# A change to a kernel

A Trainium2 kernel in raw Bass. Each change is traced through the code before it is run; then its result is given, and at the end why.

## The inputs

From the reference program:

~~~python
D_MODEL = 1024
BATCH = 1
SEQ = 512
DEPTH = 2
DEC_BATCH = 1
DEC_SEQ = 64
PAST_LEN = 128
CHUNK = 64
N_PAR_LAYERS = (DEPTH + 1) // 2
N_GM_LAYERS = DEPTH // 2
POOL_WINDOWS = (2, 4, 8, 16)
POOL_GROUPS = 4
POOL_GROUP_DIM = D_MODEL // 8
POOL_WIDTH = POOL_GROUPS * POOL_GROUP_DIM
POOL_STATE = max(POOL_WINDOWS) - 1
N_HEADS = 8
HEAD_DIM = D_MODEL // 16
N_KV_HEADS = 4
Q_PER_KV = N_HEADS // N_KV_HEADS
ATT_WIDTH = N_HEADS * HEAD_DIM
N_IDX_HEADS = 8
IDX_DIM = 64
TOPK_MAX = 256
Q_BLOCK = 128
ROPE_THETA = 500000.0
MIX_WIDTH = POOL_WIDTH + ATT_WIDTH
GM_CHUNK = 128
GM_HALF = D_MODEL
GM_GROUPS = 8
GM_GROUP_DIM = GM_HALF // GM_GROUPS
N_EXPERT_GROUPS = 4
EXPERTS_PER_GROUP = 8
N_EXPERTS = N_EXPERT_GROUPS * EXPERTS_PER_GROUP
TOPK_IN_GROUP = 2
D_EXPERT = D_MODEL // 4
MOE_BLOCK = 128
RMS_EPS = 1e-6
LN_EPS = 1e-5
kernel_name = "hybrid_pool_dsa_gmlp_hmoe_stream_step"
~~~

The reference program's inputs, by name, type and shape:

~~~text
x_prompt: float32 [1, 512, 1024]
x_sample: float32 [1, 64, 1024]
cache_k: float32 [1, 1, 128, 4, 64]
cache_v: float32 [1, 1, 128, 4, 64]
cache_idx_k: float32 [1, 1, 128, 64]
state_pool: float32 [1, 1, 15, 512]
norm_mix: float32 [2, 1024]
norm_ffn: float32 [2, 1024]
norm_final: float32 [1024]
par_w_in: float32 [1, 1024, 2120]
par_pool_w: float32 [1, 4, 128, 128]
par_pool_scale: float32 [1, 512]
par_w_out: float32 [1, 1024, 1024]
gm_w_in: float32 [1, 1024, 2048]
gm_ln_g: float32 [1, 1024]
gm_ln_b: float32 [1, 1024]
gm_ws: float32 [1, 8, 128, 128]
gm_bs: float32 [1, 8, 128]
gm_w_out: float32 [1, 1024, 1024]
moe_router_group: float32 [2, 1024, 4]
moe_router_expert: float32 [2, 1024, 32]
moe_w_gate: float32 [2, 32, 1024, 256]
moe_w_up: float32 [2, 32, 1024, 256]
moe_w_down: float32 [2, 32, 256, 1024]
~~~

## The kernel

This version passes the check below. Parts that the changes do not touch are left out, as marked.

~~~python
from contextlib import ExitStack
import numpy as np
import concourse.bass as bass
from concourse import mybir
F32 = mybir.dt.float32
F32R = mybir.dt.float32r
BF16 = mybir.dt.bfloat16
I32 = mybir.dt.int32
U32 = mybir.dt.uint32
ALU = mybir.AluOpType
ACT = mybir.ActivationFunctionType
AX = mybir.AxisListType
P = 128
D = 1024
C = D // P
TP, TS = 512, 64
T = TP + TS
PAST = 128
ROWS = [P] * (TP // P) + [TS]
T0 = [P * j for j in range(len(ROWS))]
NT = len(ROWS)
# ... lines 22 to 39 left out
COLUMN = list(range(AFTER)) + [PAIRS] + list(range(AFTER, PAIRS))
# ... lines 41 to 92 left out
def build(nc, a, out):
    es = ExitStack()
    with es:
        sb = lambda name, shape, dt=F32: es.enter_context(nc.sbuf_tensor(name, shape, dt))
        sem = lambda name: es.enter_context(nc.semaphore(name))
        ps = [es.enter_context(nc.psum_tensor(f"bank{i}", [P, 512], F32)) for i in range(8)]
        dram = lambda name, shape, dt=F32: nc.dram_tensor(name, shape, dt, kind="Internal").ap()
        h_rows = [dram(f"h_rows{l}", [T, D]) for l in range(2)]
        y_rows = [dram(f"y_rows{l}", [2 * T, D]) for l in range(2)]
        x = sb("x", [P, NT, D])
# ... lines 103 to 107 left out
        mid = sb("mid", [P, 7168])
        dw_at = place()
        dw = sb("dw", [P, 2, C, 512])
        gain = sb("gain", [P, D])
# ... lines 112 to 115 left out
        st = sb("st", [P, 64])
        eps = sb("eps", [P, 3])
# ... lines 118 to 120 left out
        gates = sb("gates", [P, NT, 2])
# ... lines 122 to 130 left out
        at = [0]
        def cut(mem, n):
            v = mem[:, at[0]:at[0] + n]
            at[0] += n
            return v
        qiT = cut(ring, 4 * T).rearrange("p (a t) -> p a t", a=4)
        kiT = cut(ring, TP)
        kiTs = cut(ring, PAST + TS)
        kic = cut(ring, 64)
        kdi = cut(ring, 256).rearrange("p (b n) -> p b n", b=2)
        rl = cut(ring, 4096).rearrange("p (a n) -> p a n", a=8)
        kdc = rl[:, 6:8, :].rearrange("p a n -> p (a n)")[:, 0:640].rearrange("p (a n) -> p a n", a=5)
        assert at[0] <= 8192
        at[0] = 8192
        R = cut(ring, NT * QKV).rearrange("p (j n) -> p j n", j=NT)
        qT = cut(ring, 4 * T).rearrange("p (a t) -> p a t", a=4)
        kT = cut(ring, NKV * TP).rearrange("p (a t) -> p a t", a=NKV)
        kTs = cut(ring, NKV * (PAST + TS)).rearrange("p (a t) -> p a t", a=NKV)
        index = cut(ring, NT * TP).rearrange("p (j n) -> p j n", j=NT)
        vc = cut(ring, 256)
        assert at[0] <= 24576
        wgu = [ring[:, 12288 * b:12288 * b + 8192].rearrange("p (e w c n) -> p e w c n", e=2, w=2, c=C) for b in range(2)]
        wgu.append(dw[:, :, :, :].rearrange("p e c n -> p (e c n)").rearrange("p (e w c n) -> p e w c n", e=2, w=2, c=C))
        wdn = [ring[:, 12288 * b + 8192:12288 * b + 12288].rearrange("p (e c n) -> p e c n", e=2, c=2) for b in range(2)]
        wdn.append(hT[:, :, :].rearrange("p c t -> p (c t)")[:, 0:4096].rearrange("p (e c n) -> p e c n", e=2, c=2))
        ut = mid[:, 0:2 * T].rearrange("p (b n) -> p b n", b=2)
        um = mid[:, 2 * T:3 * T]
        lng, lnb = ring[:, 20480:21504], ring[:, 21504:22528]
        wsr = ring[:, 22528:23552].rearrange("p (g n) -> p g n", g=8)
# ... lines 160 to 165 stand in the diff
        kd = mid[:, 5120:6144].rearrange("p (b a n) -> p b a n", b=2, a=4)
        hTn = mid[:, 5120:6144].rearrange("p (c t) -> p c t", c=C)
        junk = mid[:, 6144:6656].bitcast(BF16)
        hT4 = mid[:, 6656:7168].rearrange("p (c t) -> p c t", c=C)
        ckr = mid[:, 2048:2304]
        dT = mid[:, 0:4 * T].rearrange("p (g t) -> p g t", g=NG)
        line = mid[:, 2304:2304 + NG * LINE].rearrange("p (g t) -> p g t", g=NG)
        ta, tb = mid[:, 4728:4728 + LINE], mid[:, 4728 + LINE:4728 + 2 * LINE]
        pool_out = [ta[:, 0:PW_], tb[:, 0:PW_]]
        heads_in = [[R[:, j, lo + P * g:lo + P * (g + 1)] for lo in (OQI, OQ) for g in range(4)] for j in range(NT)]
        rt = mid[:, 6144:6528].rearrange("p (a n) -> p a n", a=4)
        pw = mid[:, 6528:7040].rearrange("p (g n) -> p g n", g=NG)
        sp15 = sb("sp15", [HIST, 512])
        xg = hr
        xT = mid[:, 2048:4096].rearrange("p (b c n) -> p b c n", b=2, c=C)
        yb = mid[:, 4096:6144].rearrange("p (b n) -> p b n", b=2)
        sg, hh = mid[:, 6144:6400], mid[:, 6400:6656]
        hhT = mid[:, 6656:7168].rearrange("p (b c n) -> p b c n", b=2, c=2)
        cb = ring[:, 10240:20480].rearrange("p (j k n) -> p j k n", j=NT, k=2)
        v = mid[:, 2048:7168].rearrange("p (j n) -> p j n", j=NT)
        hTf = ring[:, 0:C * T].rearrange("p (c t) -> p c t", c=C)
        rounded = lambda name, shape, at: nc.alloc_sbuf_tensor_at(name, shape, F32R, offset=at)
        hTl = rounded("hT_low", [P, C, T], ring_at)
        hTh = rounded("hT_high", [P, C, T], hT_at)
        dwl = rounded("dw_low", [P, 2, C, 512], dw_at)
        high = [rounded(f"dw_high{i}", [P, C, 512], ring_at + 4 * lo) for i, lo in enumerate((4608, 8704))] * 3
        gTh = rounded("gated_high", [P, C, T], ring_at + 4 * 12800)
        gTl = rounded("gated_low", [P, C, T], ring_at + 4 * 17408)
        rq = mid[:, 2048:6144]
# ... lines 195 to 239 left out
        s_cache, s_gain, s_wr = sem("cache_loaded"), sem("gain_loaded"), sem("router_loaded")
# ... lines 241 to 243 left out
        s_ssq, s_h, s_tp, s_ht = sem("squares"), sem("rows_normed"), sem("rows_turned"), sem("hT_written")
        s_eps = sem("eps_set")
        s_gx, s_rt4, s_rc4 = sem("last_rows_by_gain"), sem("last_rows_turned"), sem("last_rows_copied")
# ... lines 247 to 250 left out
        s_res = sem("residual_added")
# ... lines 252 to 263 left out
        s_ge, s_gat = sem("gate_exp"), sem("gates")
# ... lines 265 to 270 left out
        s_lg3, s_lgc, s_root4, s_xt1 = (sem("logits_of_three_tiles"), sem("three_tiles_logits_copied"), sem("last_root"),
# ... lines 272 to 285 left out
        s_cl = [sem(f"y_loaded{j}") for j in range(NT)]
# ... lines 287 to 302 left out
        UNIT = {t: n for n, t in enumerate(t for t in tasks if t[0] not in ("turn", "index"))}
# ... lines 304 to 317 left out
        def _(sp):
# ... lines 319 to 334 left out
            def load_gain(n):
                src = [a["norm_mix"][0], a["norm_ffn"][0], a["norm_mix"][1], a["norm_ffn"][1], a["norm_final"]][n]
                if n:
                    sp.wait_ge(s_h, NT * n)
                sp.dma_start(gain[:, :], src.partition_broadcast(P)).then_inc(s_gain, 16)
# ... lines 340 to 344 left out
            def weights(w, l, e, dst, signal):
                sp.dma_start(dst, a[w][l, bass.ds(e, 1)].rearrange("e (p c) n -> p (e c) n", c=C)).then_inc(signal, 16)
# ... lines 347 to 350 left out
            def downs(l, es_, dst, signal):
                for k in range(2):
                    sp.dma_start(dst[:, k], a["moe_w_down"][l, bass.ds(es_[k], 1)]
                                 .rearrange("e (p c) n -> p (e c) n", c=2)).then_inc(signal, 16)
            def store_rows(n, l, tiles=range(NT)):
                for j in tiles:
                    sp.wait_ge(s_h, NT * n + j + 1)
                    sp.dma_start(h_rows[l][T0[j]:T0[j] + ROWS[j], :], row(n, j)[0:ROWS[j], :]).then_inc(s_hst[j % 2], 16)
            def experts(l):
# ... lines 360 to 369 left out
                sp.wait_ge(s_ord, l + 1)
                fill(3, 0, 1)
                for i in range(4, 8):
                    fill(i, i % 3, i - 2)
                with sp.Fori(4, AFTER // 2) as r:
                    fill(2 * r, 0, 2 * r - 1)
                    fill(2 * r + 1, 1, 2 * r)
                fill(AFTER, 0, AFTER - 1)
                for i in range(AFTER + 1, PAIRS):
                    fill(i, i % 2, i)
                if l == 0:
                    dense(7)
                sp.wait_ge(s_ovf, l + 1)
                npairs = sp.value_load(ovf[0:1, NOV + 1:NOV + 2], min_val=0, max_val=NOV // 2)
                with sp.If(npairs > 0):
                    with sp.Fori(0, npairs) as m:
                        sp.wait_ge(o_d[l], m + 1)
                        es_ = [sp.value_load(ovf[0:1, bass.ds(2 * m + k, 1)], min_val=0, max_val=NE - 1) for k in range(2)]
                        for k, e in enumerate(es_):
                            weights("moe_w_gate", l, e, wgu[0][:, k, 0], o_wga[l])
                        for k, e in enumerate(es_):
                            weights("moe_w_up", l, e, wgu[0][:, k, 1], o_wgu[l])
                        for k, e in enumerate(es_):
                            sp.dma_start(wdn[0][:, k], a["moe_w_down"][l, bass.ds(e, 1)]
                                         .rearrange("e (p c) n -> p (e c) n", c=2)).then_inc(o_wd[l], 16)
                with sp.Else():
                    pass
            def third_pair(l, k):
                sp.wait_ge(s_dwf, 6 * (l + 1) + 1 - k)
# ... lines 399 to 405 stand in the diff
            load_gain(0)
            sp.dma_start(con[:, :], a["con"]).then_inc(s_con, 16)
            sp.dma_start(x[:, 1, :], a["x_prompt"][0, P:2 * P, :]).then_inc(s_xl[1], 16)
            dense(0)
            for j in range(2, 4):
                sp.dma_start(x[:, j, :], a["x_prompt"][0, P * j:P * j + P, :]).then_inc(s_xl[j], 16)
            sp.dma_start(x[0:TS, 4, :], a["x_sample"][0]).then_inc(s_xl[4], 16)
            sp.dma_start(kic, a["cache_idx_k"][0, 0]).then_inc(s_cache, 16)
            sp.dma_start(ckr, a["cache_k"][0, 0].rearrange("s h d -> s (h d)")).then_inc(s_cache, 16)
            sp.dma_start(vc, a["cache_v"][0, 0].rearrange("s h d -> s (h d)")).then_inc(s_cache, 16)
            sp.dma_start(sp15[:, :], a["state_pool"][0, 0]).then_inc(s_cache, 16)
            dense(1)
            sp.dma_start(pscale[:, :], a["par_pool_scale"][0].rearrange("(g p) -> p g", p=P), allow_slow_non_contiguous=True).then_inc(s_small, 16)
            load_router(0)
            sp.wait_ge(s_ssq, NT)
            sp.dma_start(pw[:, :, :], a["par_pool_w"][0].rearrange("g c d -> c g d")).then_inc(s_pwl, 16)
            load_gain(1)
            for q in range(2, 5):
                dense(q)
            sp.wait_ge(s_pev, UNIT["state", 1] + 1)
            for k in range(2):
                sp.dma_start(out[5 + 4 * k][0, 0], pool_out[k][0:HIST, :]).then_inc(s_poo, 16)
            dense(5)
            sp.wait_ge(s_ia, 4 * NIH)
            gate_ups(0, (0, 1), 0)
            dense(6)
            downs(0, (4, 5), wdn[2], s_wd[2])
            sp.wait_ge(s_rope, 2 * NT)
            for o, lo, w in ((2, OK_, 256), (3, OV, 256), (4, OKI, 64)):
                dst = out[o][0, 0] if o == 4 else out[o][0, 0].rearrange("t h d -> t (h d)")
                sp.dma_start(dst.rearrange("(j p) n -> p j n", p=P), R[:, 0:4, lo:lo + w]).then_inc(s_kvo, 16)
                dst = out[o + 4][0, 0] if o == 4 else out[o + 4][0, 0].rearrange("t h d -> t (h d)")
                sp.dma_start(dst, R[0:TS, 4, lo:lo + w]).then_inc(s_kvo, 16)
# ... lines 439 to 454 left out
            combine(0)
            dense(8)
            for b in range(2):
                sp.dma_start(*((lng, a["gm_ln_g"][0].partition_broadcast(P)) if b else
                               (lnb, a["gm_ln_b"][0].partition_broadcast(P)))).then_inc(s_gml, 16)
            sp.dma_start(wsr, a["gm_ws"][0].rearrange("g t s -> t g s")).then_inc(s_gml, 16)
            load_router(1)
            load_gain(3)
            dense(9)
            sp.wait_ge(s_wst, 1)
            sp.dma_start(gbT, a["gm_bs"][0].partition_broadcast(P)).then_inc(s_gbt, 16)
            dense(10)
            sp.wait_ge(s_ln, NT)
            sp.dma_start(out[10][0, 0], v[0:TS, 4, :]).then_inc(s_gvo, 16)
            dense(11)
            dense(12)
            gate_ups(1, (0, 1), 0, (0,))
            downs(1, (4, 5), wdn[2], s_wd[2])
            third_pair(1, 1)
            gate_ups(1, (0, 1), 0, (1,))
            store_rows(3, 1, range(0, 3))
            sp.wait_ge(s_dwf, 13)
            downs(1, (0, 1), wdn[0], s_wd[0])
            store_rows(3, 1, range(3, 4))
            gate_ups(1, (2, 3), 1, (0,))
            store_rows(3, 1, range(4, NT))
            gate_ups(1, (2, 3), 1, (1,))
            for b in range(2):
                sp.wait_ge(s_xg[b], 16 * FILLED[b] + 16)
            third_pair(1, 0)
            downs(1, (2, 3), wdn[1], s_wd[1])
# ... lines 486 to 493 stand in the diff
            sp.wait_ge(s_hst[1], 16 * 6)
            sp.wait_ge(s_gvo, 16)
            sp.wait_ge(s_poo, 16 * 2)
        @block.gpsimd
        def _(pool):
            done = [0]
            def link(ins):
                done[0] += 1
                ins.then_inc(s_pc, 1)
                pool.wait_ge(s_pc, done[0])
            pool.memset(st[:, 18:46], 1.0).then_inc(s_eps, 1)
# ... lines 505 to 510 stand in the diff
            pool.wait_ge(s_pev, UNIT["pool", 7] + 1)
            pool.wait_ge(s_pz, 1)
            pool.wait_ge(s_te, 1)
            for g in range(NG):
                src, w = line[:, g, :], 1
                for i in range(g + 1):
                    dst = (ta, tb)[i % 2]
                    w *= 2
                    link(pool.tensor_tensor(dst[:, w - 1:LINE], src[:, w - 1:LINE], src[:, w - 1 - w // 2:LINE - w // 2], ALU.add))
                    src = dst
                dst = (ta, tb)[(g + 1) % 2]
                pool.tensor_tensor(dst[:, XP0:XP0 + 16], src[:, XP0:XP0 + 16], c_("rcnt", NG)[:, g, :], ALU.mult)
                link(pool.tensor_scalar(dst[:, XP0 + 16:LINE], src[:, XP0 + 16:LINE], 1.0 / w, None, ALU.mult))
                pool.tensor_tensor(dT[:, g, 0:TP], dst[:, XP0:XP0 + TP], line[:, g, XP0:XP0 + TP], ALU.subtract)
                link(pool.tensor_tensor(dT[:, g, TP:T], dst[:, XS0:LINE], line[:, g, XS0:LINE], ALU.subtract))
                pool.nop().then_inc(s_dt, 1)
            def carry(signal, to, before):
                pool.wait_ge(signal, before)
                pool.tensor_tensor(cell[:, to:to + 1], cell[:, 4:5], cell[:, 5:6], ALU.add).then_inc(signal, 1)
            def gather(l, n, b, signal):
                pool.indirect_dma_start(xg[:, b, :], None, h_rows[l], bass.IndirectOffsetOnAxis(ap=tab[:, n, 0:1], axis=0),
                                        bounds_check=T - 1, oob_is_err=False).then_inc(signal, 16)
            def scatter(l, i, b):
                pool.wait_ge(s_yea, i + 1 + STEPS * l)
                pool.wait_ge(s_yed, i + 1 + STEPS * l)
                pool.indirect_dma_start(y_rows[l], bass.IndirectOffsetOnAxis(ap=tab[:, COLUMN[i], 1:2], axis=0), yb[:, b, :], None,
                                        bounds_check=2 * T - 1, oob_is_err=False).then_inc(s_sc[b], 16)
            def weights_low(q):
                for k in range(2):
                    pool.wait_ge(s_hi, 2 * (q - 7) + k + 1)
                    part = dw[:, q % 2, 4 * k:4 * k + 4, :]
                    pool.tensor_tensor(dwl[:, q % 2, 4 * k:4 * k + 4, :], part, high[q - 7][:, 4 * k:4 * k + 4, :].bitcast(F32),
                                       ALU.subtract).then_inc(s_lo, 1)
            def hT_low(j, written, before):
                pool.wait_ge(written, before + j + 1)
                cols = slice(T0[j], T0[j] + ROWS[j])
                pool.tensor_tensor(hTl[:, :, cols], hTf[:, :, cols], hTh[:, :, cols].bitcast(F32), ALU.subtract).then_inc(s_hl, 1)
            for l in range(2):
# ... lines 549 to 568 left out
                    pool.tensor_tensor(cell[:, 2 * l + 1:2 * l + 2], cell[:, 4:5], cell[:, 5:6], ALU.add).then_inc(o_cry[l], 1)
                    pool.wait_ge(s_sc[1], 16 * FILLED[1] * (l + 1))
                    pool.nop().then_inc(o_fr[l], 1)
                    with pool.Fori(0, npairs) as m:
                        pool.wait_ge(o_t[l], m + 1)
                        carry(o_cry[l], 2 * l + 1, 7 * m + 1)
                        pool.tensor_copy(gix[:, :], tab[:, bass.ds(m + STEPS + 1, 1), :].rearrange("p a v -> p (a v)")).then_inc(o_cry[l], 1)
                        carry(o_cry[l], 2 * l + 1, 7 * m + 3)
                        pool.indirect_dma_start(xg[:, 1, :], None, h_rows[l], bass.IndirectOffsetOnAxis(ap=gix[:, 0:1], axis=0),
                                                bounds_check=T - 1, oob_is_err=False).then_inc(o_xg[l], 16)
                        pool.wait_ge(o_y[l], 2 * m + 2)
                        carry(o_cry[l], 2 * l + 1, 7 * m + 4)
                        pool.tensor_copy(six[:, :], tab[:, bass.ds(m + STEPS, 1), :].rearrange("p a v -> p (a v)")).then_inc(o_cry[l], 1)
                        carry(o_cry[l], 2 * l + 1, 7 * m + 6)
                        pool.indirect_dma_start(y_rows[l], bass.IndirectOffsetOnAxis(ap=six[:, 1:2], axis=0), yb[:, 1, :], None,
                                                bounds_check=2 * T - 1, oob_is_err=False).then_inc(o_sc[l], 16)
                        pool.wait_ge(o_sc[l], 16 * m + 16)
                        pool.wait_ge(o_xg[l], 16 * m + 32)
                        carry(o_cry[l], 2 * l + 1, 7 * m + 7)
                        pool.nop().then_inc(o_fr[l], 1)
                with pool.Else():
                    pass
                for b in range(2):
                    pool.wait_ge(s_sc[b], 16 * FILLED[b] * (l + 1))
                pool.wait_ge(o_xg[l], 16)
                pool.nop().then_inc(s_moe[l], 1)
                if l == 0:
                    for j in range(NT):
                        hT_low(j, s_ht, TURNS[2])
# ... lines 598 to 603 stand in the diff
                return act.activation(dst, src, ACT.Copy, scale=scale)
            def split(q):
                act.wait_ge(s_dw[q % 2], 16 * (q // 2 + 1))
                if q == 8:
                    act.wait_ge(s_res, 15)
                elif q > 8:
                    act.wait_ge(s_dwf, q - 1)
                for k in range(2):
                    copy(high[q - 7][:, 4 * k:4 * k + 4, :], dw[:, q % 2, 4 * k:4 * k + 4, :]).then_inc(s_hi, 1)
            def turned(j, dsts, low=None, at=None):
                low = 2 * (j % 2) if low is None else low
                at = T0[j] if at is None else at
                for dst in dsts:
                    for k in range(2):
                        ins = copy(dst[:, 4 * k:4 * k + 4, at:at + ROWS[j]],
                                   ps[low + k][:, :].rearrange("p (c t) -> p c t", c=4)[:, :, 0:ROWS[j]])
                return ins
            def square(n, j, before):
                if n == 0:
                    act.wait_ge(s_xl[j], 16)
                else:
                    act.wait_ge(s_res, before)
                act.activation(junk[0:ROWS[j], :], x[0:ROWS[j], j, :], ACT.Square, scale=D ** -0.5,
                               accum_out=st[0:ROWS[j], j:j + 1]).then_inc(s_ssq, 1)
                act.wait_ge(s_ssq, NT * n + j + 1)
                act.activation(st[0:ROWS[j], 5 + j:6 + j], st[0:ROWS[j], j:j + 1], ACT.Sqrt, bias=eps[0:ROWS[j], 0:1]).then_inc(s_rs, 1)
            def hT_copy(n, j, low=None):
                act.wait_ge(s_tp, TURNS[n] + j + 1)
                if n in (1, 3):
# ... lines 633 to 638 left out
            def last_copy(l, hf):
                act.wait_ge(s_rt4, 2 * l + hf + 1)
                copy(hT4[:, 4 * hf:4 * hf + 4, :], ps[hf][:, :].rearrange("p (c t) -> p c t", c=4)[:, :, 0:TS]).then_inc(s_rc4, 1)
            def last_rows(l):
                act.wait_ge(s_root4, l + 1)
                copy(row(2 * l + 1, 4)[0:TS, :], row(2 * l + 1, 4)[0:TS, :], st[0:TS, 18:19]).then_inc(s_h, 1)
            def norm(n):
                before = lambda j: [0, 10, 15, 25, 30][n] - NT + j + 1
                ahead = n % 2 == 0
                if ahead:
                    square(n, 0, before(0))
                for j in range(NT):
                    if n == 3 and j == NT - 1:
                        last_copy(1, 0)
                    if not ahead:
                        square(n, j, before(j))
                    elif j + 1 < NT:
                        square(n, j + 1, before(j + 1))
                        if n == 2 and j + 1 == NT - 1:
                            split(8)
                    if n == 3 and j == NT - 1:
                        last_copy(1, 1)
                        last_rows(1)
                    elif n < 4:
                        hT_copy(n, j)
            act.wait_ge(s_eps, 3)
            act.activation(eps[:, 2:3], eps[:, 0:1], ACT.Sqrt)
            norm(0)
            def proj_copy(q, j):
# ... lines 668 to 670 left out
                if ROWS[j] == P:
                    copy(R[:, j, order(q):order(q) + QC], acc[:, 0:QC]).then_inc(s_pev, 1)
                else:
                    h = QC // 2
                    copy(R[0:TS, j, order(q):order(q) + h], acc[0:TS, 0:h])
                    copy(R[0:TS, j, order(q) + h:order(q) + QC], acc[TS:P, 0:h]).then_inc(s_pev, 1)
            def heads_turned(j):
# ... lines 678 to 680 left out
                copy(qT[:, :, T0[j]:T0[j] + ROWS[j]], b0[:, :, 0:ROWS[j]], -SCALE)
                dst = kT[:, :, T0[j]:T0[j] + P] if j < 4 else kTs[:, :, PAST:PAST + TS]
                copy(dst, b1[:, :, 0:ROWS[j]]).then_inc(s_te, 1)
            for task in tasks:
                if task[0] == "proj":
                    proj_copy(task[1], task[2])
                elif task[0] == "pool":
# ... lines 688 to 691 left out
                    if m % 2 == 0:
                        copy(line[:, g, XP0:XP0 + HALF], acc[:, 0:HALF]).then_inc(s_pev, 1)
                    else:
                        copy(line[:, g, XP0 + HALF:XP0 + TP], acc[:, 0:TP - HALF])
                        copy(line[:, g, XS0:LINE], acc[:, TP - HALF:HALF]).then_inc(s_pev, 1)
                elif task[0] == "state":
# ... lines 698 to 700 left out
                    copy(pool_out[task[1]][0:HIST, :], unit_bank(n)[0:HIST, :]).then_inc(s_pev, 1)
                elif task[0] == "map":
# ... lines 703 to 706 left out
                    if g < NG:
                        copy(R[:, 0:4, OQI + P * g:OQI + P * (g + 1)], acc[:, :].rearrange("p (j t) -> p j t", j=4),
                             pscale[:, g:g + 1]).then_inc(s_pev, 1)
                    else:
                        for k in range(NG):
                            ins = copy(heads_in[4][k][:, 0:TS], acc[:, TS * k:TS * (k + 1)], pscale[:, k:k + 1])
                        ins.then_inc(s_pev, 1)
                elif task[0] == "turn":
# ... lines 715 to 721 left out
                    if i == 0:
                        copy(kiTs[:, 0:PAST], b0[:, 0, :])
                        copy(line[:, :, XS0 - HIST:XS0], ps[0][:, 128:192].rearrange("p (g n) -> p g n", g=4)[:, :, 0:HIST])
                        copy(kTs[:, :, 0:PAST], b1).then_inc(s_te, 1)
                    else:
                        j = i - 1
                        copy(qiT[:, :, T0[j]:T0[j] + ROWS[j]], b0[:, :, 0:ROWS[j]])
                        dst = kiT[:, T0[j]:T0[j] + P] if j < 4 else kiTs[:, PAST:PAST + TS]
                        copy(dst, b1[:, 0, 0:ROWS[j]]).then_inc(s_te, 1)
# ... lines 731 to 738 left out
            def exp(u):
# ... lines 740 to 742 left out
                act.activation(sm[0:r, u % 4, 0:n], sm[0:r, u % 4, 0:n], ACT.Exp, bias=st[0:r, 20 + u % 4:21 + u % 4],
                               scale=-1.0, accum_out=st[0:r, 10 + u % 4:11 + u % 4]).then_inc(s_ex, 1)
            def probsT(u):
# ... lines 746 to 751 left out
                src, dst = (z.rearrange("p (c n) -> p c n", c=4) for z in (ps[u % 2][:, :], pT[:, u % 2, :]))
                if b < 4:
                    copy(dst[:, 0:b + 1, :], src[:, 0:b + 1, :]).then_inc(s_pte, 1)
                else:
                    copy(dst[:, 0, 0:TS], src[:, 0, 0:TS])
                    copy(dst[0:TS, 1, 0:TS], src[0:TS, 1, 0:TS]).then_inc(s_pte, 1)
            def heads(g):
                b, k = g // NKV, g % NKV
                act.wait_ge(s_pv, 2 * g + 2)
                copy(heads_in[b][4 + k][:, 0:ROWS[b]], ps[4][:, 0:ROWS[b]]).then_inc(s_oe, 1)
            exp(0)
            exp(1)
            for g in range(NP2):
# ... lines 765 to 774 left out
                if g >= 8:
                    j = g // 4 - 2
                    if g % 4 == 0:
                        square(1, j, 2 * j + 2)
                    elif g % 4 == 2:
                        hT_copy(1, j, 0)
            act.activation(eps[:, 2:3], eps[:, 0:1], ACT.Sqrt)
            square(1, 3, 8)
            hT_copy(1, 3, 2)
            last_copy(0, 0)
            square(1, 4, 10)
            last_copy(0, 1)
            last_rows(0)
            def experts(l):
# ... lines 789 to 791 left out
                def turned(i, b, first=False, halves=2):
# ... lines 793 to 795 left out
                    for k in range(halves):
                        ins = copy(xT[:, b, 4 * k:4 * k + 4, :], ps[k][:, :].rearrange("p (c t) -> p c t", c=4))
                    ins.then_inc(s_xte, 1)
                def rest(i, b, g, first=False, last=False):
# ... lines 800 to 808 left out
                    copy(yb[:, b, 512:1024], ps[7][:, :]).then_inc(s_yea, 1)
# ... lines 810 to 819 left out
                with act.If(npairs > 0):
                    with act.Fori(0, npairs) as m:
                        act.wait_ge(o_t[l], m + 1)
                        for k in range(2):
                            ins = copy(xT[:, 1, 4 * k:4 * k + 4, :], ps[k][:, :].rearrange("p (c t) -> p c t", c=4))
# ... lines 825 to 829 left out
                        copy(yb[:, 1, 512:1024], ps[7][:, :]).then_inc(o_y[l], 1)
# ... lines 831 to 833 left out
            act.activation(eps[:, 2:3], eps[:, 0:1], ACT.Sqrt)
            split(7)
            norm(2)
            for n in range(2 * NT):
                j = n % NT
                if n == NT + 1:
                    split(9)
                act.wait_ge(s_gps, n + 1)
                act.activation(v[0:ROWS[j], j, (n // NT) * 512:(n // NT + 1) * 512], ps[4 + n % 4][0:ROWS[j], :],
                               ACT.Gelu_apprx_tanh).then_inc(s_gev, 1)
            def v_roots():
                act.wait_ge(s_va, NT)
                act.activation(st[:, 46:51], st[:, 37:46:2], ACT.Sqrt, bias=eps[:, 1:2]).then_inc(s_vr, 1)
            def u_gelu(n):
                act.wait_ge(s_gps, 2 * NT + n + 1)
                if n >= 2:
                    act.wait_ge(s_gtl, n - 1)
                for k in range(2):
                    ins = act.activation(ut[:, n % 2, k * HALF:(k + 1) * HALF], ps[u_bank(n) + k][:, 0:HALF], ACT.Gelu_apprx_tanh)
                ins.then_inc(s_gev, 1)
            def gated_high(n):
                act.wait_ge(s_gu, n + 1)
                copy(gTh[:, n, :], ut[:, n % 2, :]).then_inc(s_gth, 1)
            v_roots()
            u_gelu(0)
            for n in range(C):
                if n + 1 < C:
                    u_gelu(n + 1)
                gated_high(n)
                if n in (0, 4):
                    split(10 + n // 4)
            split(12)
# ... lines 866 to 873 stand in the diff
            def link(ins):
                done[0] += 1
                ins.then_inc(s_dc, 1)
                dve.wait_ge(s_dc, done[0])
            def inverse_root(r, square, root, e, dst):
                link(dve.reciprocal(dst, root))
                link(dve.scalar_tensor_tensor(st[0:r, 60:61], square, e, dst, ALU.add, ALU.mult))
                link(dve.tensor_scalar(st[0:r, 60:61], st[0:r, 60:61], dst, 3.0, ALU.mult, ALU.subtract))
                link(dve.scalar_tensor_tensor(dst, st[0:r, 60:61], -0.5, dst, ALU.mult, ALU.mult))
            def norm_tile(n, j):
                r = ROWS[j]
                dve.wait_ge(s_rs, NT * n + j + 1)
                inverse_root(r, st[0:r, j:j + 1], st[0:r, 5 + j:6 + j], 1e-6, st[0:r, 14 + j:15 + j])
                if n in (1, 3) and j == NT - 1:
                    dve.nop().then_inc(s_root4, 1)
                    return
                if j >= 2 and n < 4:
                    dve.wait_ge(s_tp, TURNS[n] + j - 1)
                if j >= 2 and n in (1, 3):
                    dve.wait_ge(s_hst[j % 2], 16 * ((3 - j % 2) * (n // 2) + j // 2))
                dve.scalar_tensor_tensor(row(n, j)[0:r, :], x[0:r, j, :], st[0:r, 14 + j:15 + j], gain[0:r, :],
                                         ALU.mult, ALU.mult).then_inc(s_h, 1)
            def last_by_gain(n, hf):
                cols = slice(hf * 512, hf * 512 + 512)
                if hf == 0:
                    dve.wait_ge(s_tp, TURNS[n] + 3)
                    dve.wait_ge(s_hst[0], 16 * (3 * (n // 2) + 2))
                dve.wait_ge(s_res, (9 + hf, 20 + 5 * hf)[n // 2])
                dve.tensor_tensor(row(n, 4)[0:TS, cols], x[0:TS, 4, cols], gain[0:TS, cols], ALU.mult).then_inc(s_gx, 1)
            def norm(n, first):
                first(0)
                dve.wait_ge(s_gain, 16 * (n + 1))
                for j in range(NT):
                    if j + 1 < NT:
                        first(j + 1)
                    norm_tile(n, j)
            def rope(j, lo, nh, dup, dst_n):
# ... lines 911 to 920 left out
                dve.tensor_tensor(x1, t[0], t[1], ALU.subtract)
# ... lines 922 to 928 left out
            norm(0, lambda j: None)
# ... lines 930 to 981 left out
            def masked(u):
# ... lines 983 to 991 left out
                dve.tensor_tensor_reduce(sm[0:r, u % 4, 0:n], ps[2 + u % 2][0:r, 0:n], index[0:r, b, 0:n], 1.0, 3.0e38,
                                         ALU.add, ALU.min, st[0:r, 20 + u % 4:21 + u % 4]).then_inc(s_sm, 1)
            def normed(u):
# ... lines 995 to 997 left out
                link(dve.reciprocal(st[0:r, 56 + u % 2:57 + u % 2], st[0:r, 10 + u % 4:11 + u % 4]))
                dve.tensor_scalar(sm[0:r, u % 4, 0:n], sm[0:r, u % 4, 0:n], st[0:r, 56 + u % 2:57 + u % 2], None,
                                  ALU.mult).then_inc(s_pr, 1)
            def tile_add(n):
# ... lines 1002 to 1006 left out
                if r == P:
                    dve.tensor_tensor(xs, xs, acc[0:r, :], ALU.add).then_inc(s_res, 1)
                else:
                    dve.tensor_tensor(xs[:, 0:256], xs[:, 0:256], acc[0:r, 0:256], ALU.add)
                    dve.tensor_tensor(xs[:, 256:512], xs[:, 256:512], acc[r:P, 0:256], ALU.add).then_inc(s_res, 1)
            def choose(lo, hi):
# ... lines 1013 to 1016 left out
                link(dve.tensor_tensor(lg4, lg4, mg[:, t, :].to_broadcast([P, n, NGRP]), ALU.subtract))
# ... lines 1018 to 1028 left out
                dve.tensor_tensor(gdf[:, t, 0:1], me[:, t, 1:2], me[:, t, 0:1], ALU.subtract)
# ... lines 1030 to 1043 left out
            for g in range(NP2):
# ... lines 1045 to 1051 left out
                elif g == 4:
                    dve.wait_ge(s_pev, NPRE)
                    dve.memset(ps[6][64:P, 144:180], 0.0).then_inc(s_lz, 1)
                    dve.wait_ge(s_gain, 32)
# ... lines 1056 to 1069 left out
            def dense_out(k):
                dve.wait_ge(s_gev, 2 * NT + C)
                dve.memset(ps[4][64:P, 144:180], 0.0).then_inc(s_lz, 1)
                dve.wait_ge(s_gain, 16 * (2 * k + 2))
                for n in range(2 * NT):
# ... lines 1075 to 1078 left out
                    dve.tensor_tensor(xs, xs, out_bank(n)[0:r, :], ALU.add).then_inc(s_res, 1)
# ... lines 1080 to 1086 left out
            def route(l):
# ... lines 1088 to 1090 left out
                link(dve.tensor_scalar(ls[:, 4, :], logit_bank[l][:, 144:180], st[:, 18:19], None, ALU.mult))
# ... lines 1092 to 1104 left out
                link(dve.tensor_tensor(dlt, exc, c_("base"), ALU.subtract))
# ... lines 1106 to 1134 left out
                link(dve.tensor_tensor(by_half(step_), by_half(c_("kept")), ret, ALU.subtract))
# ... lines 1136 to 1144 left out
                dve.scalar_tensor_tensor(gap, colp[:, KEPT // 2:KEPT // 2 + 1], had, now, ALU.mult, ALU.subtract)
                link(dve.scalar_tensor_tensor(moved, c_("iota")[:, 0:PAIRS], float(KEPT // 2), mine, ALU.is_equal, ALU.subtract))
                link(dve.scalar_tensor_tensor(colv, moved, gap, colp, ALU.mult, ALU.subtract))
# ... lines 1148 to 1163 left out
                link(dve.reciprocal(gates[:, :, 0:1], gdf[:, :, 0:1]))
                dve.tensor_tensor(gates[:, :, 1:2], gates[:, :, 0:1], gsm[:, :, 1:2], ALU.mult).then_inc(s_gat, 1)
# ... lines 1166 to 1201 left out
            def combine(l, j):
                r = ROWS[j]
                dve.wait_ge(s_cl[j], 16 * (l + 1))
                link(dve.scalar_tensor_tensor(x[0:r, j, :], cb[0:r, j, 0, :], gates[0:r, j, 0:1], x[0:r, j, :],
                                              ALU.mult, ALU.add))
                dve.scalar_tensor_tensor(x[0:r, j, :], cb[0:r, j, 1, :], gates[0:r, j, 1:2], x[0:r, j, :],
                                         ALU.mult, ALU.add).then_inc(s_res, 1)
            route(0)
            experts(0)
            for k in range(2):
                dve.wait_ge(s_hi, k + 1)
                part = dw[:, 1, 4 * k:4 * k + 4, :]
                dve.tensor_tensor(dwl[:, 1, 4 * k:4 * k + 4, :], part, high[0][:, 4 * k:4 * k + 4, :].bitcast(F32),
                                  ALU.subtract).then_inc(s_lo, 1)
            norm(2, lambda j: combine(0, j))
            for k in range(2):
                dve.wait_ge(s_hi, 3 + k)
                part = dw[:, 0, 4 * k:4 * k + 4, :]
                dve.tensor_tensor(dwl[:, 0, 4 * k:4 * k + 4, :], part, high[1][:, 4 * k:4 * k + 4, :].bitcast(F32),
                                  ALU.subtract).then_inc(s_lo, 1)
# ... lines 1222 to 1227 left out
            for j in range(NT):
                r = ROWS[j]
                dve.wait_ge(s_gev, NT + j + 1)
                for k in range(2):
                    ins = dve.bn_stats(st[0:r, 24 + 6 * k:30 + 6 * k], v[0:r, j, k * 512:k * 512 + 512])
                link(ins)
                dve.bn_aggr(st[0:r, 36 + 2 * j:38 + 2 * j], st[0:r, 24:36]).then_inc(s_va, 1)
                dve.wait_ge(s_va, j + 1)
                dve.scalar_tensor_tensor(v[0:r, j, :], v[0:r, j, :], st[0:r, 36 + 2 * j:37 + 2 * j], lng[0:r, :], ALU.subtract, ALU.mult).then_inc(s_vc, 1)
            dve.wait_ge(s_vc, NT)
            dve.wait_ge(s_vr, 1)
            var, inv, t5 = st[:, 37:46:2], st[:, 51:56], st[:, 56:61]
            link(dve.reciprocal(inv, st[:, 46:51]))
            link(dve.scalar_tensor_tensor(t5, var, 1e-5, inv, ALU.add, ALU.mult))
            link(dve.tensor_tensor(t5, t5, inv, ALU.mult))
            link(dve.tensor_scalar(t5, t5, -3.0, -0.5, ALU.add, ALU.mult))
            link(dve.tensor_tensor(inv, inv, t5, ALU.mult))
            for j in range(NT):
                r = ROWS[j]
                dve.scalar_tensor_tensor(v[0:r, j, :], v[0:r, j, :], st[0:r, 51 + j:52 + j], lnb[0:r, :], ALU.mult, ALU.add).then_inc(s_ln, 1)
            def gate(n):
                lo = 2 * (n % 2)
                dve.wait_ge(s_mx, n + 1)
                dve.wait_ge(s_gbt, 16)
                if n:
                    dve.wait_ge(s_gu, n)
                dve.tensor_tensor(um[:, 0:TP].rearrange("p (j t) -> p j t", j=4), ps[lo][:, :].rearrange("p (j t) -> p j t", j=4),
                                  gbT[:, n, :].unsqueeze(1).to_broadcast([P, 4, P]), ALU.add)
                dve.tensor_tensor(um[:, TP:T], ps[lo + 1][:, 0:TS], gbT[:, n, 0:TS], ALU.add).then_inc(s_mxe, 1)
                dve.wait_ge(s_mxe, n + 1)
                dve.wait_ge(s_gev, 2 * NT + n + 1)
                dve.tensor_tensor(ut[:, n % 2, :], ut[:, n % 2, :], um, ALU.mult).then_inc(s_gu, 1)
                dve.wait_ge(s_gth, n + 1)
                dve.tensor_tensor(gTl[:, n, :], ut[:, n % 2, :], gTh[:, n, :].bitcast(F32), ALU.subtract).then_inc(s_gtl, 1)
            for n in range(C):
                gate(n)
# ... lines 1264 to 1270 stand in the diff
                return pe.transpose(dst, src, ident[0:k, 0:k])
            def norm_turn(n, j, low=None):
                r = ROWS[j]
                pe.wait_ge(s_h, NT * n + j + 1)
                if low is None:
                    low = 2 * (j % 2)
                    if j >= 2:
                        pe.wait_ge(s_ht, TURNS[n] + j - 1)
                for c in range(C):
                    src = row(n, j)[0:r, c * P:(c + 1) * P] if n in (1, 3) else row(n, j)[0:r, c:D:C]
                    ins = turn(ps[low + c // 4][:, (c % 4) * P:(c % 4) * P + r], src, r)
                ins.then_inc(s_tp, 1)
            pe.wait_ge(s_con, 16)
            norm_turn(0, 0)
            norm_turn(0, 1)
            def split_product(acc, q, j, hi, lo, ready=None, between=None):
                cols = slice(T0[j], T0[j] + ROWS[j])
                for c in range(C):
                    if between is not None:
                        between(c)
                    if ready is not None:
                        pe.wait_ge(ready, c + 1)
                    for n, (left, right) in enumerate(((hi, high[q - 7]), (hi, dwl[:, q % 2]), (lo, high[q - 7]))):
                        ins = pe.matmul(acc, left[:, c, cols], right[:, c, :],
                                        start=(c == 0 and n == 0), stop=(c == C - 1 and n == 2))
                return ins
            def late_low_product(acc, q, j, hi, lo, between):
                cols = slice(T0[j], T0[j] + ROWS[j])
                pe.wait_ge(s_hth, j + 1)
                for c in range(C):
                    if c == C // 2:
                        between()
                    for n, right in enumerate((high[q - 7], dwl[:, q % 2])):
# ... lines 1304 to 1425 left out
            def last_turn(l, hf):
                pe.wait_ge(s_gx, 2 * l + hf + 1)
                if hf == 0:
                    pe.wait_ge(s_ht, TURNS[2 * l + 1] + 3)
                for c in range(4):
                    ins = turn(ps[hf][:, c * P:c * P + TS], row(2 * l + 1, 4)[0:TS, (4 * hf + c) * P:(4 * hf + c + 1) * P], TS)
# ... lines 1432 to 1460 left out
            def probs_turn(g):
# ... lines 1462 to 1468 left out
                for u in (2 * g, 2 * g + 1):
                    pe.wait_ge(s_pr, u + 1)
                    for c, (k, _) in enumerate(chunks(b)):
                        ins = turn(ps[u % 2][0:k, c * P:c * P + r], sm[0:r, u % 4, c * P:c * P + k], r)
                    ins.then_inc(s_ptp, 1)
            def values(g):
# ... lines 1475 to 1482 left out
                for c, (k, vals) in enumerate(ch):
# ... lines 1484 to 1488 left out
            def out_steps(n):
# ... lines 1490 to 1494 left out
                if n >= 2:
                    pe.wait_ge(s_res, n - 1)
# ... lines 1497 to 1533 left out
            def dense_out(k):
                for n in range(2 * NT):
# ... lines 1536 to 1541 left out
                    if n >= 3:
                        pe.wait_ge(s_res, 15 * k + n - 2)
# ... lines 1544 to 1579 left out
            def experts(l):
                def turn_rows(b):
                    for c in range(C):
                        ins = turn(ps[c // 4][:, (c % 4) * P:(c % 4 + 1) * P], xg[:, b, c:D:C], P)
# ... lines 1584 to 1689 left out
            def u_in(n):
# ... lines 1691 to 1694 left out
                for c in range(C):
                    for i, (w, rows) in enumerate(((high[q - 7], hTh), (dwl[:, q % 2], hTh), (high[q - 7], hTl))):
# ... lines 1697 to 1728 left out
_OUTS = [(1, TP, D), (1, TS, D), (1, 1, TP, NKV, HD), (1, 1, TP, NKV, HD), (1, 1, TP, HD), (1, 1, HIST, PW_),
         (1, 1, TS, NKV, HD), (1, 1, TS, NKV, HD), (1, 1, TS, HD), (1, 1, HIST, PW_), (1, 1, TS, D)]
def kernel(**inputs):
# ... lines 1732 to 1740 left out
    outs = [nc.dram_tensor(f"out_{i}", shape, F32, kind="ExternalOutput").ap() for i, shape in enumerate(_OUTS)]
# ... lines 1742 to 1744 left out
~~~

## The check

Each version is built for the chip and then run in the instruction-level simulator with its race detector on. The run must end, and the outputs must be finite and agree with the reference within bounds. A version can fail by a data race, a semaphore race, a deadlock, NaN or inf, wrong values, a read of memory that it has not written, or a refusal by the build. The simulator fills memory that was never written with NaN and refuses most reads of bytes that still belong to an earlier tile.

## Change 1, to the kernel above

~~~diff
--- before.py
+++ after.py
@@ -160,6 +160,7 @@
         gbT = wsr
         wsm = ring[:, 23552:24576].rearrange("p (g n) -> p g n", g=8)
         hr = mid[:, 0:2048].rearrange("p (b n) -> p b n", b=2)
+        LAST = [NT - 1] + list(range(NT - 1))
         row = lambda n, j: mid[:, j * D:(j + 1) * D] if n == 4 else hr[:, j % 2, :]
         sm = mid[:, 2048:4096].rearrange("p (a n) -> p a n", a=4)
         pT = mid[:, 4096:5120].rearrange("p (a n) -> p a n", a=2)
@@ -399,7 +400,7 @@
                 gate_ups(l, (4, 5), 2, (k,))
             def combine(l):
                 sp.wait_ge(s_moe[l], 1)
-                for j in range(NT):
+                for j in (LAST if l else range(NT)):
                     sp.dma_start(cb[0:ROWS[j], j], y_rows[l][2 * T0[j]:2 * (T0[j] + ROWS[j]), :]
                                  .rearrange("(p k) n -> p k n", k=2)).then_inc(s_cl[j], 16)
             sp.dma_start(x[:, 0, :], a["x_prompt"][0, 0:P, :]).then_inc(s_xl[0], 16)
@@ -486,8 +487,8 @@
             load_gain(4)
             experts(1)
             combine(1)
-            for j in range(NT):
-                sp.wait_ge(s_h, 4 * NT + j + 1)
+            for k, j in enumerate(LAST):
+                sp.wait_ge(s_h, 4 * NT + k + 1)
                 dst = out[0][0, T0[j]:T0[j] + P, :] if j < 4 else out[1][0]
                 sp.dma_start(dst, row(4, j)[0:ROWS[j], :]).then_inc(s_hst[j % 2], 16)
             sp.wait_ge(s_hst[0], 16 * 9)
@@ -505,6 +506,7 @@
             pool.memset(eps[:, 0:1], 1e-6).then_inc(s_eps, 1)
             pool.memset(eps[:, 1:2], 1e-5).then_inc(s_eps, 1)
             link(pool.memset(cell[:, :], 0.0))
+            link(pool.memset(st[:, 62:63], -0.5))
             pool.memset(line[:, :, 0:HIST], 0.0).then_inc(s_pz, 1)
             link(pool.memset(index[:, 0, 0:P], 0.0))
             pool.memset(index[0:64, 0, 64:P], FAR).then_inc(s_m0, 1)
@@ -598,6 +600,15 @@
                     pool.wait_ge(s_lo, 4)
                     for q in range(9, 13):
                         weights_low(q)
+            for k, j in enumerate(LAST):
+                r = ROWS[j]
+                pool.wait_ge(s_ssq, 4 * NT + k + 1)
+                square, dst, t = st[0:r, j:j + 1], st[0:r, 14 + j:15 + j], st[0:r, 61:62]
+                link(pool.tensor_scalar(t, square, 1e-6, None, ALU.add))
+                link(pool.tensor_tensor(dst, t, st[0:r, 62:63], ALU.pow))
+                link(pool.tensor_tensor(t, t, dst, ALU.mult))
+                link(pool.tensor_scalar(t, t, dst, 3.0, ALU.mult, ALU.subtract))
+                pool.tensor_scalar(dst, t, -0.5, dst, ALU.mult, ALU.mult).then_inc(s_root4, 1)
         @block.scalar
         def _(act):
             def copy(dst, src, scale=1.0):
@@ -866,8 +877,18 @@
             act.wait_ge(s_gvo, 16)
             norm(3)
             experts(1)
-            act.activation(eps[:, 2:3], eps[:, 0:1], ACT.Sqrt)
-            norm(4)
+            def last_square(k):
+                j = LAST[k]
+                act.wait_ge(s_res, 5 * NT + k + 1)
+                act.activation(junk[0:ROWS[j], :], x[0:ROWS[j], j, :], ACT.Square, scale=D ** -0.5,
+                               accum_out=st[0:ROWS[j], j:j + 1]).then_inc(s_ssq, 1)
+            last_square(0)
+            for k, j in enumerate(LAST):
+                if k + 1 < NT:
+                    last_square(k + 1)
+                act.wait_ge(s_root4, 2 + k + 1)
+                act.wait_ge(s_gx, 4 + k + 1)
+                copy(row(4, j)[0:ROWS[j], :], row(4, j)[0:ROWS[j], :], st[0:ROWS[j], 14 + j:15 + j]).then_inc(s_h, 1)
         @block.vector
         def _(dve):
             done = [0]
@@ -1264,7 +1285,23 @@
             dense_out(1)
             route(1)
             experts(1)
-            norm(4, lambda j: combine(1, j))
+            def final_by_gain(k):
+                j = LAST[k]
+                r = ROWS[j]
+                dve.wait_ge(s_res, 5 * NT + k + 1)
+                dve.tensor_tensor(row(4, j)[0:r, :], x[0:r, j, :], gain[0:r, :], ALU.mult).then_inc(s_gx, 1)
+            for k, j in enumerate(LAST):
+                r = ROWS[j]
+                dve.wait_ge(s_cl[j], 32)
+                link(dve.scalar_tensor_tensor(x[0:r, j, :], cb[0:r, j, 0, :], gates[0:r, j, 0:1], x[0:r, j, :],
+                                              ALU.mult, ALU.add))
+                if k:
+                    final_by_gain(k - 1)
+                else:
+                    dve.wait_ge(s_gain, 16 * 5)
+                dve.scalar_tensor_tensor(x[0:r, j, :], cb[0:r, j, 1, :], gates[0:r, j, 1:2], x[0:r, j, :],
+                                         ALU.mult, ALU.add).then_inc(s_res, 1)
+            final_by_gain(NT - 1)
         @block.tensor
         def _(pe):
             def turn(dst, src, k):
~~~

### Trace

**Step 1, the hunks in order.**
- A: `LAST = [4, 0, 1, 2, 3]`.
- B: `combine(1)` on SP loads `cb` in LAST order, with `s_cl[j]` still per tile.
- C: the output stores follow LAST and wait `s_h` at 21 to 25.
- D: a linked Pool memset puts -0.5 into `st[:, 62:63]`.
- E: a Pool loop of four linked operations and a last one with `s_root4` touches `st` columns j, 14+j, 61 and 62.
- F: ACT loses the eps Sqrt and `norm(4)`, and gains `last_square` and an in-place scaled copy that increments `s_h`.
- G: DVE loses `norm(4, ...)`, and gains combines interleaved with `final_by_gain`, which increments `s_gx`.

**Step 2, loads of `cb`.** SP waits `s_moe[1]`, then issues tiles 4, 0, 1, 2, 3. Each tile has its own semaphore, and layer 0 left 16 on each. DVE waits `s_cl[j]` at 32, so 32 means that tile's full second load. The slot `cb[0:64, 4]` is indexed by j, unaffected by order. The reorder changes no byte.

**Step 3, DVE by hand.** At k=0, j=4, r=64: wait `s_cl[4]`, linked first combine, wait `s_gain` 80, second combine raises `s_res` from 25 to 26. The base of 25 is 10 + 5 + 10, as the old `before` table had (30 - 5 + j + 1). At k=1, j=0: linked first combine on x tile 0, then `final_by_gain(0)` waits `s_res` 26 and writes `row(4,4)`, `s_gx` = 5; the second combine gives 27. At k=4, j=3: `final_by_gain(3)` waits 29 and gives `s_gx` = 8; the combine gives 30. The trailing call waits 30 and gives 9. Is x read before it is complete? The self-wait on `s_res` closes that for each k, and the first combine is linked before the second reads it.

**Step 4, gain.** `load_gain(4)` waits `s_h` at 20, a value reached by ACT's `last_rows(1)` in layer 1, before any new increment. `final_by_gain` is always behind the 80 wait. Norm 3's readers of gain are behind `s_h` as in the old order, since the new code adds no earlier reader.

**Step 5, row bytes.** `row(4,4)` is `mid[4096:5120]`, which is `yb[:,0]`; `row(4,0)` and `row(4,1)` are `xg`; rows 2 and 3 are `xT`. Could an expert scatter still read `yb`? Pool waits both `s_sc` totals before raising `s_moe[1]`; SP waits that, and DVE waits `s_cl`. The gathers into `xg` are ahead of it too (`o_xg` 16, and the pair loop's waits). The rows end at column 5120 and `junk` starts at 6144, so they are disjoint. `junk` lies over `sg` and `hh`, which are idle once `s_res` reaches 26.

**Step 6, ACT by hand.** `last_square(0)` waits 26, reads x tile 4, writes `junk` and `st[0:64,4:5]`, and gives `s_ssq` 21. Then `last_square(1)` waits 27, `s_ssq` 22. Next come `s_root4` 3, `s_gx` 5 and the copy of row 4, `s_h` 21. At k=2: `last_square(3)` waits 29, then `s_root4` 5, `s_gx` 7, `s_h` 23. At k=4 there is no square: `s_root4` 7, `s_gx` 9, `s_h` 25. Copy with a pointer scale already serves `last_rows`. The copy reads rows written by DVE and `st` written by Pool, both behind waits.

**Step 7, is `junk` written twice unordered?** The old `square` waited `s_ssq` after each write. Squares 0 and 1 now follow with only the `s_res` 27 wait between, and 27 does not depend on `s_ssq` 21. Both writes are on ACT, same partitions for the overlap, same access pattern. The Trainium skill (the TensorE page and the PSUM page) states that the ScalarE queue is strict FIFO, so both come from one in-order stream; nothing ever reads `junk`. The sums go to different columns. What remains is whether the race detector asks for a semaphore on a same-engine write after write, which no printed line settles. This stays a residual risk. Later squares have Pool-derived waits for older squares in between: before square 2, ACT waited `s_root4` 3, which implies square 0 only.

**Step 8, Pool by hand.** k=0 waits `s_ssq` 21, reads column 4, and writes t = a = square + 1e-6. Then y = a^-0.5 goes into column 18, t = a·y, t = a·y² - 3, and dst = -0.5·t·y = 0.5·y·(3 - a·y²). That is the Newton step of `inverse_root`, with the same epsilon. Each read after write is behind a link. The last instruction reads t and dst and is not linked.

Does k=1's first write to column 61 race with that read? `s_ssq` 22 does not order it. The Q7 hazard in the Trainium skill's GPSIMD page concerns reading partitions that a different core wrote. Here each core handles its own partitions in its own sequence, so the older read precedes the newer write. It is a same-engine write after read with the same detector question as in step 7.

**Step 9, operands.** All are SBUF fp32 with `[r,1]` shapes, and no PSUM is given to Pool. A pointer scalar first and 3.0 second copies the DVE form; -0.5 with a pointer second mixes an immediate and one pointer. `tensor_tensor` with `ALU.pow` on Pool is new, and the Trainium skill does not say whether pow is accepted there. The exponent is a memset column rather than an immediate, and the base is positive, so no NaN arises.

**Step 10, columns 61 and 62.** Visible users reach 60 (`t5` is 56:61, and `st[0:r, 60:61]`). Pool's opening memset covers 18 to 45. Omitted lines might use 61 or 62; the printed ones do not. Column 62 is written and linked by Pool itself. Column 18 was read by `route(1)` and by `last_rows(1)`: the former is linked on DVE before `s_res` 26, the latter precedes the squares on ACT's queue. The writes to columns 14 to 17 come after DVE's norm 3 reads, again through `s_res` 26 and `s_ssq`.

**Step 11, mixed incrementers.** `s_root4` reached 2 through DVE, and ACT consumed 2 before square 0, so Pool's increments cannot meet an older wait. `s_gx` is incremented only by DVE; PE's wait for 4 precedes layer 1's last rows. `s_h` 21 to 25 come only from ACT, after the SP wait of 20. `s_rs` for n=4 has no waiter left. Pool's extra link counts through `done`, and no printed line waits on `s_pc` elsewhere.

**Step 12, end of run.** Stores of tiles 4, 0 and 2 raise `s_hst[0]` to 144 and tiles 1 and 3 raise `s_hst[1]` to 96, matching the final waits. The chain SP load, DVE, ACT square, Pool root, ACT copy, SP store has no backward edge, so no cycle forms.

**Step 13, weighing.** No certain fault appears. The doubts are the unwaited `junk` overwrite, the reuse of column 61, and pow on Pool. The riskiest new access is ACT's in-place copy of `row(4, j)`, closed by `act.wait_ge(s_gx, 4 + k + 1)` with `act.wait_ge(s_root4, 2 + k + 1)`. The expectation is a pass, with a data race the likeliest alternative.

Verdict before the run: it passes the check (chance of passing: 70 in 100).

### Result

The version failed with a data race.

~~~text
RaceCondition: Single-core race (core 0)
WRITE(mid) without proper synchronization with prior op WRITE(mid) which is Activation instruction #490, but this WRITE is only synchronized with Activation instructions through #489.
Prior Instruction I-2813 : ACT Activation wait:S[residual_added]>=26 out=[dt.bfloat16@mid_set+12288:[[14336, 64], [1, 1024]], dt.float32@st_set+4:[[64, 64], [1, 1]]] in=[dt.float32@x_set+4096:[[5120, 64], [1, 1024]], 0, 0.03125, 0] func=ActivationFunctionType.Square  update:S[squares]++1
Current Instruction I-2815 : ACT Activation wait:S[residual_added]>=27 out=[dt.bfloat16@mid_set+12288:[[14336, 128], [1, 1024]], dt.float32@st_set:[[64, 128], [1, 1]]] in=[dt.float32@x_set:[[5120, 128], [1, 1024]], 0, 0.03125, 0] func=ActivationFunctionType.Square  update:S[squares]++1
~~~

## Trying a fix

Step 7 named it: I-2813 (#490) is `last_square(0)`, I-2815 `last_square(1)`; its `s_res` 27 proves nothing about `s_ssq` 21. Each square must await its predecessor. Step 8's column 61 reuse is the same slip on Pool, mended by awaiting the previous `s_root4`.

~~~diff
--- before.py
+++ after.py
@@ -604,4 +604,5 @@
                 r = ROWS[j]
                 pool.wait_ge(s_ssq, 4 * NT + k + 1)
+                pool.wait_ge(s_root4, 2 + k)
                 square, dst, t = st[0:r, j:j + 1], st[0:r, 14 + j:15 + j], st[0:r, 61:62]
                 link(pool.tensor_scalar(t, square, 1e-6, None, ALU.add))
@@ -881,4 +882,5 @@
                 j = LAST[k]
                 act.wait_ge(s_res, 5 * NT + k + 1)
+                act.wait_ge(s_ssq, 4 * NT + k)
                 act.activation(junk[0:ROWS[j], :], x[0:ROWS[j], j, :], ACT.Square, scale=D ** -0.5,
                                accum_out=st[0:ROWS[j], j:j + 1]).then_inc(s_ssq, 1)
~~~

The ACT waits run from 20 to 24, each reached by earlier squares, so `junk` is rewritten only after the previous square completes. Pool waits 2 to 6 on `s_root4`: DVE supplies 2, Pool's earlier roots the rest, so neither adds a cycle. Left over are the numerics of `ALU.pow` on Pool, a user of column 61 or 62 in left-out lines, or a race that the first one hid. A pass is clearly likelier. Chance of passing: 85 in 100.

The patched version passed the check.

The run confirms that the two waits together pass; the patched version was not run on a chip. The `s_ssq` wait is a real order that cures the reported pair. The Pool wait answers no message: column 61 is a read followed by a write, and no run tested that hunk alone, so "the same slip" is not proven. It may be more order than needed. No other printed place shows the need for one.

## Why change 1 failed

The rule that decides comes from the message: two ACT instructions that write the same bytes need a wait (or an explicit drain) that covers the first one's completion, directly or through another engine, and issue order does not count.

In the passing kernel, `square` protected `junk` with `act.wait_ge(s_ssq, NT * n + j + 1)` before its Sqrt. The change dropped the Sqrt and that wait together.

The skill's PSUM page calls the ScalarE queue strict FIFO. No printed line reads `junk`, and the sums go to different columns. On a chip this overlap would likely harm nothing (not run).

The trace in hindsight. Step 7 found the pair and then let it go. It relied on the strict FIFO queue and on `junk` never being read. Those points bear on harm in a chip, not on whether the detector accepts the pair.

By the step's own count, squares 1 and 2 were unordered as well. The old `square`, with a self-wait after every `junk` write, showed the ordering that had gone. Step 13 then named the in-place copy of `row(4, j)`, which has its waits, as the riskiest access, although the `junk` overwrite was the one left without a wait. Step 7 also calls the access patterns the same, but they cover 64 and 128 partitions.

Step 8 left column 61 open in a similar way. The unlinked last `pool.tensor_scalar` reads it, and the next trip's first one overwrites it with only `s_ssq` between. All those operands start at partition 0, so each core meets only its own partitions. The patched version orders the reuse with `pool.wait_ge(s_root4, 2 + k)`; whether the reuse alone would fail is not run.

To carry over. When a change in raw Bass removes an instruction together with the wait on its own engine's semaphore, check whether that wait also separated successive writes to a shared scratch buffer. The race detector counts such same-engine writes on ACT even when nothing reads the bytes.
